# A change to a kernel

A Trainium2 kernel in raw Bass. Each change is traced through the code before it is run; then its result is given, and at the end why.

## The inputs

From the reference program:

~~~python
D_MODEL = 1024
BATCH = 1
SEQ = 512
DEPTH = 1
GRID_W = 64
CTX_LEN = 256
N_MIXERS = 2
N_CONV_LAYERS = (DEPTH + N_MIXERS - 1) // N_MIXERS
N_DELTA_LAYERS = DEPTH // N_MIXERS
CONV_WIDTH = 31
DN_HEADS = 8
DN_HEAD_DIM = D_MODEL // DN_HEADS
DN_SHORT_CONV = 5
DN_CHUNK = 64
N_DIRS = 2
DN_QKV = 3 * D_MODEL
DN_IN = 4 * D_MODEL + 2 * N_DIRS * DN_HEADS
FFN_HIDDEN = 4 * D_MODEL
EPS = 1e-6
DEPTH_2 = 2
N_DIFF_HEADS = 6
DIFF_HEAD_DIM = 64
DIFF_V_DIM = 2 * DIFF_HEAD_DIM
N_FOURIER_GROUPS = 4
FOURIER_GROUP_DIM = 64
ATTN_QK_W = N_DIFF_HEADS * 2 * DIFF_HEAD_DIM
ATTN_V_W = N_DIFF_HEADS * DIFF_V_DIM
FOURIER_W = N_FOURIER_GROUPS * FOURIER_GROUP_DIM
EVEN_IN_W = 2 * ATTN_QK_W + ATTN_V_W + FOURIER_W
EVEN_MIX_W = ATTN_V_W + FOURIER_W
CONV_K = 3
N_EXPERTS = 16
EC_CAPACITY_FACTOR = 2
D_EXPERT = 1024
ROPE_BASE = 10000.0
Q_BLOCK = 128
N_EVEN = (DEPTH_2 + 1) // 2
N_ODD = DEPTH_2 // 2
_drawn_inputs = setup_inputs
def setup_inputs(seed=0):
    out = dict(first_inputs(seed))
    for name, value in second_inputs(seed + 1).items():
        if name != "x":
            out[name + "_2"] = value
    return out
def setup_inputs(seed=0):
    import zlib
    import numpy as np
    out = dict(_drawn_inputs(seed))
    spreads = {}
    factors = {'norm1_g': 8.0,
     'norm2_g': 4.751,
     'conv_b_pw1': 8.0,
     'conv_b_dw': 6.403,
     'conv_ln_g': 8.0,
     'conv_ln_b': 8.0,
     'conv_b_pw2': 6.919,
     'norm_mix_2': 4.344,
     'norm_ffn_2': 5.709,
     'attn_q_norm_2': 8.0,
     'attn_k_norm_2': 8.0,
     'lam_q2_2': 3.125,
     'lam_k2_2': 2.686,
     'attn_subln_2': 8.0}
    for name, (base, spread) in spreads.items():
        noise = np.random.default_rng([zlib.crc32(name.encode()), seed]).standard_normal(out[name].shape)
        drawn = base * np.exp(spread * noise) if base else spread * noise
        out[name] = __import__('jax').numpy.asarray(drawn.astype(out[name].dtype))
    for name, factor in factors.items():
        out[name] = (out[name] * factor).astype(out[name].dtype)
    return out
~~~

## The kernel

This version passes the check below. Parts that the changes do not touch are left out, as marked.

~~~python
from contextlib import ExitStack
import numpy as np
import concourse.bass as bass
from concourse import mybir
F32 = mybir.dt.float32
ALU = mybir.AluOpType
ACT = mybir.ActivationFunctionType
AX = mybir.AxisListType
P = 128
D = 1024
DT = D // P
N = 512
# ... lines 13 to 15 left out
NK = N + NC
SEGS = 8
SEG = 64
TAPS = 31
PAD = TAPS // 2
SHIFTS = 4
ROUNDS = (TAPS + SHIFTS - 1) // SHIFTS
SEGP = SEG + SHIFTS * (ROUNDS - 1)
UREP = SHIFTS * SEGS * SEGP
HEADS = 6
HD = 64
QKW = HEADS * 2 * HD
E = 16
CAP = 2 * N // E
PAIRS = E // 2
# ... lines 31 to 39 stand in the diff
MOD_SUMS = {3: (3, 1), 4: (3, 2), 5: (4, 1), 6: (5, 1), 7: (6, 1), 8: (7, 1), 9: (8, 1)}
SUM_AFTER = {29: 3, 34: 4, 47: 5, 59: 6, 72: 7, 89: 8, 101: 9}
TURN_AFTER = {32: 3, 37: 4, 50: 5, 62: 6, 75: 7, 92: 8, 104: 9}
MLP_LOADS = [("w", 0), ("w", 1), ("mod", 0), ("mod", 1), ("w", 2), ("mod", 2), ("w", 3), ("mod", 3), ("w", 4), ("mod", 4),
             ("w", 5), ("mod", 5), ("mod", 6), ("mod", 7), ("w", 6), ("w", 7), ("mod", 8), ("mod", 9), ("mod", 10),
             ("mod", 11), ("w", 8), ("w", 9), ("mod", 12), ("mod", 13), ("mod", 14), ("w", 10), ("mod", 15), ("mod", 16),
# ... lines 46 to 49 left out
W2_STEPS = [(30, 30), (30, 2)]
BLK = DT * N
COL = {}
_at = 0
for _n, _w in (
    ("c", 8), ("c2", 8), ("cctx", 8), ("norm1_g", 8), ("norm2_g", 8), ("final_g", 8), ("b_pw1", 16), ("b_dw", 8),
# ... lines 56 to 66 stand in the diff
               ("iota", CAP), ("stack", 32), ("cos", N), ("sin", N)):
    KCOL[_n] = (_at, _w)
    _at += _w
KW = _at
K_FIRST = KCOL["rope"][0]
K_LAST = KCOL["cos"][0]
def constants():
    k = np.zeros((P, KW), np.float32)
    def put(name, a):
        at, w = KCOL[name]
# ... lines 77 to 88 left out
    put("dft_d", np.hstack([np.kron(np.eye(2), f(ang) / 8.0) for f in (np.cos, np.sin)]))
# ... lines 90 to 93 left out
    put("cos", np.cos(ang.astype(np.float64)))
# ... lines 95 to 100 left out
    wave_c, wave_s = np.cos(ang) / np.sqrt(N), np.sin(ang) / np.sqrt(N)
# ... lines 102 to 105 left out
def block_kernel(nc, A, out):
# ... lines 107 to 112 left out
    def tiles(engines):
        t0 = len(tile_by)
        tile_by.extend(engines)
        return t0
    def add(src, release, slot=None):
# ... lines 118 to 124 left out
                    ("mod_row", rnd + 1)) for b in range(4)]
    T_X = tiles(["dve"] * 8)
    T_V = tiles(["dve"])
    B_MOD = {0: add_mod(0)}
    T_PW1, T_CV, B_PW1 = {}, {}, {}
    for j in range(DT):
# ... lines 131 to 139 stand in the diff
                       ("tile_done", T_PW1[2 * b + 1] + 2))
    B_MOD[1] = add_mod(1)
    B_MOD[2] = add_mod(2)
    T_PW2 = tiles(["act"] * 8)
    B_PW2 = [add(blk(A["conv_w_pw2"][0], 0, b * N), ("tile_done", T_PW2 + 4 * b + 4)) for b in range(2)]
    T_W1, T_W2 = {}, {}
    for half in range(2):
        T_W1[half] = tiles(["dve", "act", "dve", "dve"] * 4)
        T_W2[half] = tiles(["dve"] * 8)
# ... lines 149 to 163 left out
    T_C = tiles(["act"] * 4)
# ... lines 165 to 172 left out
    for b, order in enumerate(IN_ORDER):
        for kind, i in order:
            if (kind, i) == ("w", NT + CT - 1):
                T_F1 = tiles(["dve", "dve", "act"])
            t = tiles(["dve" if kind == "f" else "act"])
# ... lines 178 to 181 left out
    T_F2 = tiles(["dve"] * 2)
    B_CS = add(A["dft_n"].rearrange("k p n -> p k n"), ("tile_done", T_F2 + 2), 5)
    T_WO = tiles(["dve"] * 8)
# ... lines 185 to 190 left out
    def add_route(layer):
        T_LG[layer] = tiles(["dve"])
        T_H[layer] = [tiles(["act"]) for m in range(2)]
        T_AFF[layer] = tiles(["dve"])
        T_H[layer] += [tiles(["act"]) for m in range(2, 8)]
        T_POS[layer] = tiles(["dve"])
    add_route(0)
    for part, half in UNITS:
        T_U.append(tiles(["dve", "act" if part == 1 else "dve", "dve", "dve"]))
        add(blk(A["conv_w_in_2"][0], 0, part * D + half * N), ("tile_done", T_U[-1] + 4))
    T_OO = tiles(["dve"] * 8)
# ... lines 202 to 204 left out
    T_OUT = tiles(["dve"] * 8)
# ... lines 206 to 212 left out
    for n, (src, slot) in enumerate(stream):
# ... lines 214 to 227 left out
    with ExitStack() as ctx:
        def sb(name, shape, dt=F32):
            return ctx.enter_context(nc.sbuf_tensor(name, shape, dt))
        S = {}
# ... lines 232 to 234 left out
        psum = ctx.enter_context(nc.psum_tensor("psum", [P, 8, 512], F32))
        STAT, MISC = 6, 7
        SCATTER = (6, 7, 4)
        ring = sb("ring", [P, RING * BLK])
        xT = sb("xT", [P, DT, N])
# ... lines 240 to 246 stand in the diff
        modv = sb("modv", [P, 4, 48])
        gain = sb("gain", [P, 8, DT])
        gain1 = sb("gain1", [P, DT])
        sq = sb("sq", [P, 2, N])
        rms = sb("rms", [P, N])
        rstd = sb("rstd", [P, N])
        tmp = sb("tmp", [P, 2, N])
        eps = sb("eps", [P, 1])
        n_tok = sb("n_tok", [P, 2, NT])
        ntok = sb("ntok", [P, 48])
        one = sb("one", [P, 1])
        gqk = sb("gqk", [P, 3])
        lam_in = sb("lam_in", [P, 4, HD])
        lam_pr = sb("lam_pr", [P, HD])
        lam = sb("lam", [P, 6])
        rw = sb("rw", [P, 2, DT, E])
        small = sb("small", [P, 32])
        logits = sb("logits", [P, NT, E])
        aff = sb("aff", [P, NT, E])
        pos = sb("pos", [P, NT, E])
        top8 = sb("top8", [E, 8])
        def const(name):
            at, w = KCOL[name]
            return K[:, at:at + w]
        ident, cos, sin = const("ident"), const("cos"), const("sin")
# ... lines 272 to 283 left out
        def carve(base, at, *shape):
            n = int(np.prod(shape))
            v = base[:, at:at + n]
            if len(shape) == 2:
                v = v.rearrange("p (a b) -> p a b", a=shape[0])
            if len(shape) == 3:
                v = v.rearrange("p (a b c) -> p a b c", a=shape[0], b=shape[1])
            return v
# ... lines 292 to 296 left out
        affine_rows = carve(raw_flat, 32, 4, 2, 4)
        vec_rows = carve(arena, 2 * UREP, 6, P)
        hT_flat = hT[:, :, :].rearrange("p a b -> p (a b)")
        x_tok = hT[:, :, :].rearrange("p a b -> p (a b)").rearrange("p (t d) -> p t d", t=NT)
        urep = [carve(arena, b * UREP, SHIFTS, SEGS, SEGP) for b in range(2)]
        cv = carve(arena, 2 * UREP, DT, N)
# ... lines 303 to 308 stand in the diff
        ctx_tok = carve(ring, 0, CT, D)
        t1, t2, t4 = ([carve(ring, 2048 * m + 1024 * kq, 4, H) for kq in range(2)] for m in range(3))
        t3_h = t1[1]
        mlp_sum = [carve(ring, 6144 + 1024 * m, 4, H) for m in range(2)] + [carve(arena, 8192 + 1024 * m, 4, H) for m in range(2)]
        late_sq = [tmp[:, 0, :], tmp[:, 1, :], rstd[:, :]]
        um = carve(K, KCOL["cos"][0], 2, H)
# ... lines 315 to 347 left out
        hsum4 = carve(K, KCOL["cos"][0], 4, H)
# ... lines 349 to 362 left out
        landed = [sem(f"landed{i}") for i in range(RING)]
        down_landed = sem("down_landed")
        for name in (
            "vec_in", "taps_in", "x_in", "ctx_in", "const_in", "const_rest", "small_in", "stored",
            "tile_done", "act_free", "dve_free", "act_link", "dve_link", "pool_link", "pads_zero",
            "tap_pad", "taps_ready", "c_silu", "mod_part", "w2_half", "mod_row",
# ... lines 369 to 375 stand in the diff
            "scores", "score_half", "neg_max", "probs", "sum_sq", "attn_ready", "attn_turned", "aT_sb", "pv_done", "o_in", "o_stat", "o_ms",
            "o_rms", "o_inv", "o_wide", "o_ready",
            "router_gain", "affine_in", "router_shift", "logit_parts", "logit_parts_sb", "shift_sb", "logits_ready", "soft_exp", "aff_ready", "pos_ready", "upto_in", "left_ready", "left_turned", "chosen",
            "hot_ready", "gsel_ready", "gathered", "xs_act", "xs_dve", "gselT_done", "gselT_sb",
            "gate_half", "up_half", "down_half", "down_first", "down_second", "gate_done", "up_done", "down_done", "sil_ready", "a_ready", "aT_done", "aT_act", "aT_dve",
            "y_act", "y_dve", "scattered", "acc_added",
# ... lines 382 to 385 left out
        def emptied(t0):
            return lambda j: (FREE[tile_free[t0 + j][0]], tile_free[t0 + j][1])
# ... lines 388 to 421 left out
        def rows(eng, dst, src, landing="vec_in"):
            eng.dma_start(dst, src).then_inc(S[landing], 16)
        block = ctx.enter_context(nc.Block())
        @block.sync
        def _(sp):
            def load(n):
# ... lines 428 to 431 left out
                if isinstance(src, list):
                    for m, dst in enumerate(slot_like(slot, src)):
                        sp.dma_start(dst, src[m]).then_inc(landed[slot], 16)
# ... lines 435 to 507 left out
                sp.wait_ge(S["up_half"], 2 * last + 2)
                for k0, k1, done in DOWN_PIECES:
                    load_piece(PAIRS - 1, 5, down, 1, k0, k1, done)
            def load_taps():
                for g in range(ROUNDS):
                    n = min(SHIFTS, TAPS - SHIFTS * g)
# ... lines 514 to 521 stand in the diff
                for m, name in enumerate(("lam_q1_2", "lam_k1_2", "lam_q2_2", "lam_k2_2")):
                    sp.dma_start(lam_in[:, m, :], A[name][0].partition_broadcast(P)).then_inc(S["small_in"], 16)
                for layer in range(2):
                    sp.dma_start(rw[:, layer, :, :], A["router_w_2"][layer].rearrange("(k p) e -> p k e", p=P))\
                        .then_inc(S["small_in"], 16)
            sp.dma_start(x_tok[:, :, :], A["x"][0].rearrange("(t p) d -> p t d", p=P)).then_inc(S["x_in"], 16)
            sp.dma_start(K[:, 0:K_FIRST], A["const_k"][:, 0:K_FIRST]).then_inc(S["const_in"], 16)
            for n in range(FIRST):
                load(n)
                if n == 4:
                    sp.dma_start(K[:, K_FIRST:K_LAST], A["const_k"][:, K_FIRST:K_LAST]).then_inc(S["const_rest"], 16)
# ... lines 533 to 535 left out
                if n == B_IN[1]:
# ... lines 537 to 539 left out
                    sp.wait_ge(*emptied(T_W2[1])(7))
                    sp.dma_start(K[:, K_LAST:KW], A["const_k"][:, K_LAST:KW]).then_inc(S["rope_in"], 16)
# ... lines 542 to 552 left out
            for t in range(NT):
                sp.wait_ge(*emptied(T_OUT)(NT + t))
# ... lines 555 to 557 left out
        def _(pool):
            link_n = [0]
            def link(ins):
                link_n[0] += 1
                ins.then_inc(S["pool_link"], 1)
                pool.wait_ge(S["pool_link"], link_n[0])
# ... lines 564 to 567 left out
            def mod_bias(rnd):
                a, r = divmod(rnd, 3)
                pool.wait_ge(S["mod_raw_ready"], rnd + 1 if rnd < 3 else rnd + 2)
                bias = vecT[:, COL[f"b_mod{a}"] + 16 * r:COL[f"b_mod{a}"] + 16 * r + 16]
                slots = [1, 2] if rnd == 3 else [(0, 1, 3)[a]]
                for m, v in enumerate(slots):
# ... lines 574 to 576 left out
                    else:
                        link(ins)
                pool.wait_ge(S["mod_ready"], rnd + 1)
            def sum_squares(n, heads=False):
                for j in range(1, SUMMED[n]):
                    g = DT * n + j - (DT - SUMMED[MIX1] if n > MIX1 else 0)
                    pool.wait_ge(S["sq_ready"], g + 1)
                    if j == 1:
# ... lines 585 to 589 left out
                        pool.tensor_tensor(rms[:, :], sq[:, 0, :], sq[:, 1, :], ALU.add).then_inc(S["sq_used"], 2)
                    else:
                        pool.tensor_tensor(rms[:, :], rms[:, :], sq[:, g % 2, :], ALU.add).then_inc(S["sq_used"], 1)
                    pool.wait_ge(S["sq_used"], g + 1)
            made = []
            def make_gain(n, v, part, g):
                if made:
                    pool.wait_ge(S["gains"], made[-1])
                link(pool.tensor_scalar(gain1[:, :], modv[:, v, part:part + 8], 1.0, None, ALU.add))
                made.append(len(made) + 1)
                pool.tensor_tensor(gain[:, n, :], gain1[:, :], vecT[:, COL[g[0]] + g[1]:COL[g[0]] + g[1] + 8],
# ... lines 601 to 603 left out
            final_g = vecT[:, COL["final_g"]:COL["final_g"] + 8]
            pool.wait_ge(S["const_in"], 16)
            pool.tensor_copy(feature_w[:, :, 0], const("ones_d")[:, 0:DT]).then_inc(S["feature_w"], 1)
            pool.tensor_tensor(feature_w[:, :, 1], final_g, final_g, ALU.mult).then_inc(S["feature_w"], 1)
            pool.wait_ge(S["feature_w"], 2)
            pool.tensor_tensor(feature_w[:, :, 1], feature_w[:, :, 1], feature_w[:, :, 0], ALU.mult).then_inc(S["feature_w"], 1)
# ... lines 610 to 616 stand in the diff
                    pool.wait_ge(*emptied(T_TAPS)(0))
# ... lines 618 to 623 stand in the diff
            pool.tensor_tensor(gain[:, 7, :], modv[:, 0, 16:24], vecT[:, COL["b_pw2"]:COL["b_pw2"] + 8], ALU.mult)\
                .then_inc(S["gains"], 1)
            make_gain(1, 0, 32, ("norm2_g", 0))
            sum_squares(NORM2)
            for rnd in range(3, 9):
                mod_bias(rnd)
# ... lines 630 to 641 left out
            for layer in range(2):
                for m, v in enumerate((gain[:, ROUTE_GAIN[layer], :], modv[:, ROUTE_MOD[layer], 24:32])):
# ... lines 644 to 669 left out
        def _(act):
            for name, at in (("c", 0), ("c_2", 8), ("norm2_g", 32), ("norm1_g", 24), ("conv_b_pw1", 48),
                             ("conv_b_dw", 64), ("conv_ln_g", 72), ("conv_ln_b", 80), ("conv_b_pw2", 88)):
                w = A[name].shape[1] // P
                rows(act, vec_rows[at:at + w, 0, :], A[name][0].rearrange("(r p) -> r p", p=P))
            for name, at in (("c_ctx_2", 16), ("final_g", 40)):
                rows(act, vec_rows[at:at + 8, 0, :], A[name].rearrange("(r p) -> r p", p=P))
            for name, at in (("norm_mix_2", 96), ("norm_ffn_2", 112)):
                rows(act, vec_rows[at:at + 16, 0, :], A[name].rearrange("l (r p) -> (l r) p", p=P))
            rows(act, vec_rows[0:48, 1, :], A["b_mod"][0].rearrange("(r p) -> r p", p=P))
            rows(act, vec_rows[48:96, 1, :], A["ada_b_2"][0].rearrange("(r p) -> r p", p=P))
            rows(act, vec_rows[96:120, 1, :], A["conv_w_2"][0].rearrange("k (r p) -> (k r) p", p=P))
            for m, name in enumerate(("attn_q_norm_2", "attn_k_norm_2")):
                for half in range(2):
                    rows(act, vec_rows[120 + m:121 + m, 1, half * HD:(half + 1) * HD], A[name])
            rows(act, vec_rows[122:123, 1, :], A["attn_subln_2"])
            link_n = [0]
            def link(ins):
                link_n[0] += 1
                ins.then_inc(S["act_link"], 1)
                act.wait_ge(S["act_link"], link_n[0])
# ... lines 691 to 697 left out
            def root(n, width=N):
# ... lines 699 to 701 left out
                act.activation(rms[:, 0:width], psum[:, STAT, 0:width], ACT.Sqrt, bias=eps[:, 0:1])\
                    .then_inc(S["rms_ready"], 1)
# ... lines 704 to 707 left out
            def token_root(n):
# ... lines 709 to 712 left out
                act.activation(n_tok[:, 0, :], psum[:, STAT, 0:NT], ACT.Sqrt, bias=eps[:, 0:1])\
                    .then_inc(S["rms_ready"], 1)
            def shift_halves(n, bias):
                for at, (j, half) in enumerate(HALF_ORDER):
# ... lines 717 to 719 left out
            def shift(n, dst, bias, func=ACT.Identity):
                for j in range(DT):
                    act.wait_ge(S["scaled"], DT * SCALES[n] + j + 1)
                    act.activation(dst[:, j, :], dst[:, j, :], func, bias=bias[:, j:j + 1]).then_inc(S["h_ready"], 1)
# ... lines 724 to 735 left out
            squares(NORM1, xT, emptied(T_X))
            root(NORM1)
            act.wait_ge(*emptied(T_V)(0))
            act.activation(cpad[:, :, 0:3], vecT[:, 0:24].rearrange("p (i k) -> p k i", i=3), ACT.Silu)\
# ... lines 740 to 742 left out
            act.wait_ge(S["mod_ready"], 1)
            shift(NORM1, hT, modv[:, 0, 0:8])
            def pw1(j):
                for m, dst in enumerate((glu_s, glu_a)):
                    t = T_PW1[j] + m
# ... lines 748 to 755 stand in the diff
            def spread(m):
                u = urep[m % 2]
                act.wait_ge(S["u_base"], m + 1)
                for r in (2, 3):
                    for c in range(SHIFTS):
                        ins = act.activation(u[32 * r:32 * r + 32, c, :, PAD - r:PAD - r + SEG],
                                             u[0:32, c, :, PAD:PAD + SEG], ACT.Copy)
                ins.then_inc(S["u_spread"], 1)
            def conv_out(j):
                t = T_CV[j]
# ... lines 766 to 778 stand in the diff
            mod_turned(1)
            act.wait_ge(S["mean_done"], 1)
            act.activation(tmp[:, 0, :], psum[:, STAT, :], ACT.Copy).then_inc(S["mean_sb"], 1)
            squares(LN, cv, lambda j: (S["centered"], j + 1))
            root(LN)
            shift(LN, hT, vecT[:, COL["ln_b"]:COL["ln_b"] + 8], ACT.Silu)
# ... lines 785 to 810 left out
            def hid_square(dst, src, freed=None):
                ins = act.activation(dst, src, ACT.Relu)
                if freed is None:
                    link(ins)
# ... lines 815 to 817 left out
                act.activation(dst, dst, ACT.Square).then_inc(S["hid_ready"], 1)
            for half in range(2):
                for v in range(4):
# ... lines 821 to 829 left out
                    hid_square(hid[:, 4 * v:4 * v + 2, 0:H], bank_pair(t + 1), emptied(t + 1)(0))
                    mods_before(at + 6.2)
                    act.wait_ge(*emptied(t + 2)(0))
# ... lines 833 to 835 left out
                    act.wait_ge(*emptied(t + 3)(0))
# ... lines 837 to 843 left out
            def x_square(dst, tile, lo, n, weighted):
                src = xT[:, tile:tile + n, lo:lo + (H if n == 2 else N)]
                if n == 1:
                    ins = act.activation(dst, xT[:, tile, :], ACT.Square,
                                         scale=vecT[:, COL["final_g"] + tile:COL["final_g"] + tile + 1] if weighted else 1.0)
                elif not weighted:
                    ins = act.activation(dst.rearrange("p (i n) -> p i n", i=2), src, ACT.Square)
                else:
                    for i in range(2):
                        ins = act.activation(dst[:, H * i:H * i + H], src[:, i, :], ACT.Square,
                                             scale=vecT[:, COL["final_g"] + tile + i:COL["final_g"] + tile + i + 1])
                ins.then_inc(S["x_sq"], 1)
            act.wait_ge(*emptied(T_W2[1])(3))
# ... lines 857 to 871 left out
            act.wait_ge(*emptied(T_W2[1])(5))
# ... lines 873 to 878 left out
            act.wait_ge(*emptied(T_W2[1])(7))
# ... lines 880 to 904 left out
            def unit_root(u):
# ... lines 906 to 909 left out
                act.activation(rms[:, 0:w], psum[:, STAT, 0:w], ACT.Sqrt, bias=eps[:, 0:1]).then_inc(S["qk_rms"], 1)
            u = 0
            for b, kind, i, t in in_tiles:
# ... lines 913 to 917 left out
                elif kind in "vw":
# ... lines 919 to 927 left out
                    if kind == "v":
                        dst, src = vtok[:, i, 0:N], psum[:, t % 6, :]
                    else:
                        dst, src = vtok[:, i, N:QKW], psum[:, t % 6, 0:QKW - N]
                    act.activation(dst, src, ACT.Copy).then_inc(FREE["act"], 1)
# ... lines 933 to 984 left out
            squares(FFN0, xT, emptied(T_WO), js=range(DT - 1))
            logit_parts(0)
            squares(FFN0, xT, emptied(T_WO), js=[DT - 1])
            def softmax(layer):
                act.wait_ge(S["sq_used"], DT * ROUTED[layer] + DT - (DT - SUMMED[MIX1] if layer else 0))
                act.activation(tok[:, 0, :], psum[:, STAT, 0:NT], ACT.Sqrt, bias=eps[:, 0:1]).then_inc(S["rms_ready"], 1)
# ... lines 991 to 993 left out
                for m, t in enumerate(T_H[layer]):
# ... lines 995 to 1043 left out
            for u, (part, half) in enumerate(UNITS):
                t = T_U[u]
                act.wait_ge(S["part_done"], 3 * u + 1)
                if u:
                    act.wait_ge(*emptied(T_U[u - 1])(0))
# ... lines 1049 to 1054 left out
            squares(FFN1, xT, emptied(T_OO), js=range(DT - 1))
            logit_parts(1)
            squares(FFN1, xT, emptied(T_OO), js=[DT - 1])
# ... lines 1058 to 1060 left out
        def _(pe):
# ... lines 1062 to 1074 left out
            def turn_tile(t, parts, ready=None):
                bank = begin(t)
                if ready is not None:
                    pe.wait_ge(*ready)
                for m, (src, p) in enumerate(parts):
                    w = src.shape[-1]
                    ins = pe.transpose(bank[0:w, m * P:m * P + p], src, ident[0:p, 0:p])
                ins.then_inc(S["tile_done"], 1)
            def norm_stat(n, width=N, js=range(DT)):
                for j in js:
                    if n and j == 0:
                        pe.wait_ge(S["rms_ready"], n)
# ... lines 1087 to 1096 left out
            def token_stat(n, part):
                g = DT * n + DT - 1 - (DT - SUMMED[MIX1] if n > MIX1 else 0)
                if part == 0:
                    pe.wait_ge(S["rms_ready"], n)
                    pe.wait_ge(S["sq_used"], g)
                    token_sums(rms[:, :], True, False)
# ... lines 1103 to 1105 left out
            def late_stat():
                pe.wait_ge(S["rms_ready"], MIX1)
                for m, src in enumerate(late_sq):
# ... lines 1109 to 1111 left out
                token_sums(rms[:, :], False, True).then_inc(S["n_ms"], 1)
# ... lines 1113 to 1120 left out
            def raw_logits(layer, js):
# ... lines 1122 to 1125 left out
                pe.wait_ge(*emptied((T_WO, T_OO)[layer])(js[-1]))
# ... lines 1127 to 1132 left out
            def join_logits(layer, part):
# ... lines 1134 to 1137 left out
                else:
                    pe.wait_ge(*emptied((T_WO, T_OO)[layer])(DT - 1))
# ... lines 1140 to 1149 left out
            def x_stat(src, tile, tts, w, last=False):
                for m, tt in enumerate(tts):
# ... lines 1152 to 1182 left out
            def mod_gemv(rnd):
                if rnd == 0:
                    pe.wait_ge(S["c_silu"], 1)
                else:
                    pe.wait_ge(S["mod_raw_ready"], rnd)
                for k in range(DT):
                    if k % 2 == 0:
                        w = arrived(pe, B_MOD[rnd][k // 2])
                    for q in range(4):
                        ins = pe.matmul(psum[32 * q:32 * q + 32, MISC, :], cpad[:, k, :], w[:, k % 2, q * N:(q + 1) * N],
                                        start=k == 0, stop=k == DT - 1, skip_group_check=True)
                ins.then_inc(S["mod_row"], 1)
# ... lines 1195 to 1211 left out
            for j in range(DT):
                turn_tile(T_X + j, [(x_tok[:, t, j * P:(j + 1) * P], P) for t in range(NT)])
            norm_stat(NORM1)
            pe.wait_ge(S["vec_in"], 16 * N_VEC)
            turn_tile(T_V, [(vec_rows[0:VEC_ROWS[g], g, :], VEC_ROWS[g]) for g in (0, 1)])
            mod_gemv(0)
            mod_turn(0)
            def pw1(j):
                w = arrived(pe, B_PW1[j // 2])
                for m in range(2):
                    t = T_PW1[j] + m
                    begin(t)
                    dense(t, w[m], (j % 2) * P, lambda k: hT[:, k, :], DT,
                          ready=("h_ready", 0) if j == 0 and m == 0 else None).then_inc(S["tile_done"], 1)
            def conv(j):
                t, m = T_CV[j], PE_CONV.index(j)
                u = urep[m % 2]
                bank = begin(t).rearrange("p (s w) -> p s w", s=SEGS)
                pe.wait_ge(S["taps_ready"], m + 1)
                pe.wait_ge(S["u_ready"], m + 1)
                pe.wait_ge(S["u_spread"], m + 1)
                for g in range(ROUNDS):
                    for c in range(SHIFTS):
                        ins = pe.matmul(bank[32 * c:32 * c + 32, :, :], taps[m % 2][:, g, c, :],
                                        u[:, c, :, SHIFTS * g:SHIFTS * g + SEG], start=g == 0, stop=g == ROUNDS - 1,
                                        skip_group_check=True)
                ins.then_inc(S["tile_done"], 1)
# ... lines 1239 to 1263 stand in the diff
            conv_mean(6)
            conv_mean(7).then_inc(S["mean_done"], 1)
            pe.wait_ge(S["mean_sb"], 1)
            norm_stat(LN)
            mod_gemv(2)
# ... lines 1269 to 1385 left out
            pe.wait_ge(S["rms_ready"], NORM2 + 1)
# ... lines 1387 to 1449 left out
            for b, kind, i, t in in_tiles:
# ... lines 1451 to 1458 left out
                elif kind == "c":
                    pe.wait_ge(*emptied(T_C)(3))
# ... lines 1461 to 1473 left out
                elif kind == "v" and i < 2:
# ... lines 1475 to 1479 left out
                elif kind == "v" and i == 2:
# ... lines 1481 to 1483 left out
            for m in range(3):
                pe.wait_ge(*emptied(T_F1)(m))
# ... lines 1486 to 1514 left out
            def attn_turn(it, part):
# ... lines 1516 to 1519 left out
                elif it % 2 == 0:
                    pe.wait_ge(S["aT_sb"], 2 * it + 1)
                elif it > 1:
# ... lines 1523 to 1611 left out
            def route(layer):
                for m in range(8):
                    if m == 2:
                        turn_tile(T_AFF[layer], [(aff[:, tt, :], P) for tt in range(NT)],
                                  ready=(S["aff_ready"], layer + 1))
                    half, tt = divmod(m, NT)
                    turn_tile(T_H[layer][m], [(xT[:, 4 * half + j, tt * P:(tt + 1) * P], P) for j in range(4)])
# ... lines 1619 to 1634 left out
            def experts(layer):
# ... lines 1636 to 1639 left out
                def weights(i, m, h):
                    ws = []
                    for e in range(2):
# ... lines 1643 to 1645 left out
                        elif (m + h, e) == (1, 0):
# ... lines 1647 to 1652 left out
                def product_step(ws, bank, src, h, nh, ks):
                    for k in ks:
                        for e, (_, _, w) in enumerate(ws):
# ... lines 1656 to 1659 left out
                def by_expert(i, bank, m, src, name, second=None):
                    for h in range(2):
                        if h and second is not None:
                            pe.wait_ge(*second)
                        for e, (landing, value, w) in enumerate(weights(i, m, h)):
# ... lines 1665 to 1816 left out
            for m in range(8):
# ... lines 1818 to 1820 left out
                turn_tile(T_OUT + m, [(xT[:, 4 * half + j, tt * P:(tt + 1) * P], P) for j in range(4)])
        @block.vector
        def _(dve):
            link_n = [0]
            def link(ins):
                link_n[0] += 1
                ins.then_inc(S["dve_link"], 1)
                dve.wait_ge(S["dve_link"], link_n[0])
            def scale(n, src, dst, gains, width=N, made=0):
                if n:
                    dve.wait_ge(S["scaled"], DT * SCALES[n])
                dve.wait_ge(S["rms_ready"], n + 1)
                link(dve.reciprocal(rstd[:, 0:width], rms[:, 0:width]))
                if made:
                    dve.wait_ge(S["gains"], made)
                for j in range(DT):
                    ins = dve.scalar_tensor_tensor(out=dst[:, j, :], in0=src[:, j, :], scalar=gains[:, j:j + 1],
                                                   in1=rstd[:, 0:width], op0=ALU.mult, op1=ALU.mult)
                    ins.then_inc(S["scaled"], 1)
            def token_inverse(n):
                dve.wait_ge(S["rms_ready"], n + 1)
# ... lines 1842 to 1867 left out
            def vec(name, off=0):
                return vecT[:, COL[name] + off:COL[name] + off + 8]
# ... lines 1870 to 1873 left out
            dve.memset(vec_rows[96:128, 4, 96:128], 0.0).then_inc(S["tap_pad"], 1)
# ... lines 1875 to 1880 left out
            dve.tensor_copy(vecT[:, 0:P + VEC_ROWS[1]], psum[:, T_V % 6, 0:P + VEC_ROWS[1]]).then_inc(FREE["dve"], 1)
            dve.wait_ge(*emptied(T_V)(0))
            dve.tensor_scalar(gqk[:, 0:1], vecT[:, COL["q_g"]:COL["q_g"] + 1], HD ** -0.5, None, ALU.mult)
            dve.tensor_copy(gqk[:, 1:2], vecT[:, COL["k_g"]:COL["k_g"] + 1])
            link(dve.tensor_scalar(gqk[:, 2:3], vecT[:, COL["subln"]:COL["subln"] + 1], 1.0 - LAM_INIT, None, ALU.mult))
            scale(NORM1, xT, hT, gain[:, 0, :], made=1)
            def glu(j):
                m = PE_CONV.index(j)
                u = urep[m % 2]
                dve.wait_ge(*emptied(T_PW1[j])(1))
                if m >= 2:
                    dve.wait_ge(S["tile_done"], T_CV[PE_CONV[m - 2]] + 1)
                elif m == 0:
                    dve.wait_ge(S["pads_zero"], 4)
                for r in (0, 1):
                    for c in range(SHIFTS):
                        a, s = (x[32 * c:32 * c + 32, j % 2, :].rearrange("p (s w) -> p s w", s=SEGS)
                                for x in (glu_a, glu_s))
                        ins = dve.tensor_tensor(u[32 * r:32 * r + 32, c, :, PAD - r:PAD - r + SEG], a, s, ALU.mult)
# ... lines 1900 to 1905 stand in the diff
                                       glu_s[:, j % 2, :].rearrange("p (s w) -> p s w", s=SEGS), ALU.mult))
                acc = cv[:, j, :].rearrange("p (s w) -> p s w", s=SEGS)
                for k in range(TAPS):
                    at = COL[f"w_own{m}"] + k
                    w, u = vecT[:, at:at + 1], upad[:, :, k:k + SEG]
                    if k == 0:
                        ins = dve.tensor_scalar(acc, u, w, vecT[:, COL["b_dw"] + j:COL["b_dw"] + j + 1], ALU.mult,
                                                ALU.add).then_inc(S["u_own"], 1)
                        dve.wait_ge(S["u_own"], m + 1)
                    else:
                        ins = dve.scalar_tensor_tensor(out=acc, in0=u, scalar=w, in1=acc, op0=ALU.mult, op1=ALU.add)
                        if k < TAPS - 1:
                            link(ins)
                ins.then_inc(S["conv_done"], 1)
            dve.wait_ge(S["tile_done"], T_TAPS + 1)
            for g in range(2, 6):
                w = VEC_ROWS[g]
                ins = dve.tensor_copy(vecT[:, g * P:g * P + w], psum[:, T_TAPS % 6, (g - 2) * P:(g - 2) * P + w])
                if g < 5:
                    link(ins)
            ins.then_inc(FREE["dve"], 1)
            dve.wait_ge(*emptied(T_TAPS)(0))
            link(dve.memset(upad[:, :, 0:PAD], 0.0))
            link(dve.memset(upad[:, :, PAD + SEG:UPAD], 0.0))
# ... lines 1930 to 1936 stand in the diff
                dve.tensor_tensor(cv[:, j, :], cv[:, j, :], tmp[:, 0, :], ALU.subtract).then_inc(S["centered"], 1)
            dve.wait_ge(S["centered"], DT)
            scale(LN, cv, hT, vec("ln_g"))
            for j in range(DT):
                dve.wait_ge(FREE["act"], tile_free[T_PW2 + j][1])
                dve.tensor_tensor(xT[:, j, :], xT[:, j, :], tmp[:, j % 2, :], ALU.add).then_inc(S["x_pw2"], 1)
# ... lines 1943 to 1956 left out
            def mod_step(x):
# ... lines 1958 to 1962 left out
                k, n, acc = x % 8, B_MOD[rnd][q], mod_acc(s, q)
                w, c = arrived(dve, n)[:, k, :], cpad[:, k, MOD_SUMS[s][1]:MOD_SUMS[s][1] + 1]
                if k == 0:
# ... lines 1966 to 1969 left out
                    link(dve.tensor_scalar(acc, w, c, None, ALU.mult))
                    return
                ins = dve.scalar_tensor_tensor(out=acc, in0=w, scalar=c, in1=acc, op0=ALU.mult, op1=ALU.add)
                if k < 7:
                    link(ins)
                elif s != 3:
# ... lines 1976 to 1981 left out
            def act_sums(tsum, b11, b21, b12, b22, dst, which):
                for m in which:
                    if m > 1:
                        dve.wait_ge(S["mlp_tsum"], tsum[1 if m < 4 else 2])
                    out_, a, b = ((dst[0], b12, b11), (dst[1], b22, dst[0]), (dst[2], b22, b12), (dst[3], b21, dst[1]))[m - 1]
# ... lines 1987 to 1995 left out
            def gated_to_x(value, at, lo, incs=(None, None)):
                for i in range(2):
# ... lines 1998 to 2002 left out
                    elif i:
                        link(ins)
# ... lines 2005 to 2008 left out
            def w1_outputs(half, v):
# ... lines 2010 to 2035 left out
                dve.wait_ge(*emptied(t)(0))
# ... lines 2037 to 2049 left out
            def w2_outputs(half, nh):
# ... lines 2051 to 2072 left out
                dve.wait_ge(*emptied(t)(0))
# ... lines 2074 to 2092 left out
                dve.wait_ge(*emptied(t + 2)(0))
# ... lines 2094 to 2130 left out
            link(dve.tensor_tensor(lam[:, 4:5], lam[:, 3:4], lam[:, 2:3], ALU.subtract))
            link(dve.tensor_scalar(lam[:, 5:6], lam[:, 4:5], -LAM_INIT, None, ALU.add))
            def unit_norm(u):
# ... lines 2134 to 2136 left out
                link(dve.reciprocal(rstd[:, 0:w], rms[:, 0:w]))
                g = gqk[:, 0:1] if kind == "q" else gqk[:, 1:2]
                dst = kT[:, i, N:NK] if kind == "c" else qs[:, u % 4, :]
                dve.scalar_tensor_tensor(out=dst, in0=qs[:, u % 4, 0:w], scalar=g, in1=rstd[:, 0:w], op0=ALU.mult,
# ... lines 2141 to 2144 left out
            def unit_done(u):
# ... lines 2146 to 2149 left out
                dst = qT[:, i, :] if kind == "q" else kT[:, i, 0:N]
                b = rot[0] % 2
                rot[0] += 1
                dve.tensor_tensor(t_cos[:, b, :], qs[:, u % 4, :], cos, ALU.mult)
                dve.wait_ge(S["qk_rot"], rot[0])
                link(dve.tensor_tensor(t_sin[:, b, :], psum[:, MISC, :], sin, ALU.mult))
                dve.tensor_tensor(dst, t_cos[:, b, :], t_sin[:, b, :], ALU.add).then_inc(S["qk_done"], 1)
# ... lines 2157 to 2163 left out
            for j in range(DT):
                dve.scalar_tensor_tensor(out=xT[:, j, :], in0=xT[:, j, :], scalar=vecT[:, COL["final_g"] + j:COL["final_g"] + j + 1],
# ... lines 2166 to 2200 left out
            def combine(it):
# ... lines 2202 to 2205 left out
                link(dve.reciprocal(r1, s1))
                link(dve.tensor_scalar(w, r1, s0, lam[:, 5:6], ALU.mult, ALU.mult))
# ... lines 2208 to 2232 left out
            def route_all(layer):
# ... lines 2234 to 2237 left out
                dve.wait_ge(S["rms_ready"], ROUTED[layer] + 1)
                link(dve.reciprocal(tok[:, 1, :], tok[:, 0, :]))
                dve.wait_ge(S["tile_done"], T_LG[layer] + 1)
                dve.tensor_tensor(lt, ps, wide(tok[:, 1, :]), ALU.mult).then_inc(FREE["dve"], 1)
                dve.wait_ge(*emptied(T_LG[layer])(0))
                link(dve.tensor_tensor(lt, lt, rw_shift[:, layer, :].unsqueeze(1).to_broadcast([P, NT, E]), ALU.add))
                link(dve.tensor_reduce(small[:, 16:20], lt, AX.X, ALU.max))
                dve.tensor_tensor(lt, lt, wide(small[:, 16:20]), ALU.subtract).then_inc(S["logits_ready"], 1)
                dve.wait_ge(S["soft_exp"], layer + 1)
                link(dve.tensor_reduce(small[:, 20:24], aff[:, :, :], AX.X, ALU.add))
                link(dve.reciprocal(small[:, 24:28], small[:, 20:24]))
# ... lines 2249 to 2252 left out
                for r in range(CAP // 8):
                    src = left[:, :] if r else psum[0:E, t % 6, :]
                    link(dve.max(top8[:, :], src))
                    ins = dve.match_replace(left[:, :], top8[:, :], src, -1.0)
                    if r == 0:
                        ins.then_inc(FREE["dve"], 1)
                        dve.wait_ge(*emptied(t)(0))
                    elif r < CAP // 8 - 1:
                        link(ins)
# ... lines 2262 to 2276 left out
                dve.wait_ge(*emptied(t)(0))
# ... lines 2278 to 2367 left out
            def shortconv(half):
                for i in range(4):
                    acc = mixed[:, 4 * half + i, :]
                    for k in range(3):
                        at = COL["w_conv3"] + 8 * k + 4 * half + i
                        w, z = vecT[:, at:at + 1], zpad[:, i, k:k + N]
                        if k == 0:
                            link(dve.tensor_scalar(acc, z, w, None, ALU.mult))
                        else:
                            link(dve.scalar_tensor_tensor(out=acc, in0=z, scalar=w, in1=acc, op0=ALU.mult, op1=ALU.add))
            def unit_out(u):
# ... lines 2379 to 2394 left out
                if part != 1:
                    link(fold(z22, u3_sb))
# ... lines 2397 to 2404 left out
                if part != 1:
                    dve.wait_ge(FREE["dve"], tile_free[t + 2][1])
                    link(fold(z21, u3_sb))
# ... lines 2408 to 2410 left out
                if part != 1:
# ... lines 2412 to 2415 left out
                    else:
                        link(ins)
# ... lines 2418 to 2422 left out
            link(dve.memset(zpad[:, :, 0:1], 0.0))
            link(dve.memset(zpad[:, :, N + 1:N + 2], 0.0))
# ... lines 2425 to 2458 left out
~~~

## The check

Each version is built for the chip and then run in the instruction-level simulator with its race detector on. The run must end, and the outputs must be finite and agree with the reference within bounds. A version can fail by a data race, a semaphore race, a deadlock, NaN or inf, wrong values, a read of memory that it has not written, or a refusal by the build. The simulator fills memory that was never written with NaN and refuses most reads of bytes that still belong to an earlier tile. The race detector takes semaphore waits and drains, with what follows from them, as order. Queue order serves between TensorE's matmuls and transposes, except in the row-tile case below; on another engine it does not order a compute instruction's write after an earlier compute instruction's read, whatever the distance. It also counts as data races, when nothing orders them, two engines on one PSUM bank and 32-partition quadrant, reads included; two matmuls from different row tiles of one tiling mode into one bank and quadrant; and two Pool instructions in which different Q7 cores both read or both write the same 16 partitions, the cores being counted from each operand's start partition. A wait on an engine's compute instruction covers its earlier compute instructions. Most reads of SBUF or PSUM bytes last written under another tensor's name are refused, padding included.

## Change 1, to the kernel above

~~~diff
--- before.py
+++ after.py
@@ -31,9 +31,10 @@
 H = N // 2
 EPS = 1e-6
 N_VEC = 21
-N_TAPS = 12
-PE_CONV = (0, 2, 4, 6, 7)
-DVE_CONV = (1, 3, 5)
+N_TAPS = 13
+PE_CONV = (3, 5, 6, 7)
+DVE_CONV = (0, 2, 4)
+POOL_CONV = (1,)
 UPAD = SEG + TAPS - 1
 LAM_INIT = 0.2
 RING = 6
@@ -56,11 +57,11 @@
     ("ln_g", 8), ("ln_b", 8), ("b_pw2", 8), ("mix_g", 16), ("ffn_g", 16),
     ("b_mod0", 48), ("b_mod1", 48), ("w_conv3", 24), ("q_g", 1), ("k_g", 1), ("subln", 1), ("to_next_row", 5),
     ("b_mod2", 48), ("w_own0", TAPS), ("w_own1", TAPS), ("to_next_block", 18),
-    ("w_dw", ROUNDS * 32), ("w_own2", TAPS),
+    ("w_dw", ROUNDS * 32), ("w_own2", TAPS), ("w_own3", TAPS),
 ):
     COL[_n] = _at
     _at += _w
-VEC_ROWS = [128, 123, 48 + 2 * TAPS, 128, 128, TAPS]
+VEC_ROWS = [128, 123, 48 + 2 * TAPS, 128, 128, 2 * TAPS]
 KCOL = {}
 _at = 0
 for _n, _w in (("ident", 128), ("ones_d", 128), ("ones_v", 128), ("ones_h", 128), ("rope", 128), ("dft_d", 256),
@@ -131,9 +132,10 @@
         T_PW1[j] = tiles(["act"] * 2)
         if j == 0:
             T_TAPS = tiles(["dve"])
-        if j % 2:
-            T_CV[j - 1] = tiles(["act"])
-    T_CV[DT - 1] = tiles(["act"])
+        if j == 5:
+            T_CV[3] = tiles(["act"])
+    for j in (5, 6, 7):
+        T_CV[j] = tiles(["act"])
     pw1_rows = A["conv_w_pw1"][0].rearrange("(k p) n -> p k n", p=P)
     for b in range(4):
         B_PW1[b] = add([pw1_rows[:, :, 256 * b + D * (1 - m):256 * b + D * (1 - m) + 256] for m in range(2)],
@@ -240,7 +242,7 @@
         hT = sb("hT", [P, DT, N])
         arena = sb("arena", [P, 12288])
         K = sb("K", [P, KW])
-        vecT = sb("vecT", [P, 5 * P + TAPS])
+        vecT = sb("vecT", [P, 5 * P + 2 * TAPS])
         cpad = sb("cpad", [P, DT, 32])
         mod_rows = sb("mod_rows", [P, N])
         mod_raw = sb("mod_raw", [P, 9, 2, 16])
@@ -303,6 +305,8 @@
         taps = [buf[:, :, :].rearrange("p a b -> p (a b)").rearrange("p (g c i) -> p g c i", g=ROUNDS, c=SHIFTS)
                 for buf in (sq, tmp)]
         upad = carve(arena, 2 * UREP + (DT - 1) * N, SEGS, UPAD)
+        upad_pool = carve(K, KCOL["cos"][0], SEGS, UPAD)
+        tap_u = carve(rms, 0, SEGS, SEG)
         glu_a = carve(arena, 10240, 2, N)
         glu_s = carve(arena, 11264, 2, N)
         hid = carve(arena, 0, 16, N)
@@ -369,7 +373,7 @@
             "mod_row_sb", "mod_turned", "mod_raw_ready", "mod_ready",
             "sq_ready", "sq_used", "rms_ready", "scaled", "h_ready",
             "n_ms", "n_inv", "n_wide", "half_scaled", "half_ready", "late_sq",
-            "u_base", "u_ready", "u_spread", "u_own", "conv_done", "mean_done", "mean_sb", "centered",
+            "u_base", "u_ready", "u_spread", "u_own", "u_pool", "conv_done", "conv_pool", "mean_done", "mean_sb", "centered",
             "x_pw2", "gains", "hid_ready", "mlp_wsum", "mlp_wsum4", "mlp_tsum", "mlp_part", "mlp_m1", "mlp_read",
             "x_mlp", "rope_in", "f_folded", "feature_w", "x_sq", "x_sq_used", "x_ms", "x_ms_sb", "x_rms", "x_inv", "x_wide", "x_scaled", "c_ms", "c_rms", "c_inv", "ctx_scaled", "ctx_ready", "lam_sum", "lam_exp", "qk_in",
             "qk_stat", "qk_rms", "qk_normed", "qk_rot", "qk_done",
@@ -514,8 +518,8 @@
                     rows(sp, vec_rows[32 * (g % 4):32 * (g % 4) + 32, 3 + g // 4, 0:32 * n]
                          .rearrange("q (k i) -> q k i", k=n),
                          A["conv_w_dw"][0][SHIFTS * g:SHIFTS * g + n].rearrange("k (q i) -> q k i", i=32), "taps_in")
-                for m, j in enumerate(DVE_CONV):
-                    dst = vec_rows[0:TAPS, 5, :] if m == 2 else vec_rows[48 + TAPS * m:48 + TAPS * (m + 1), 2, :]
+                for m, j in enumerate(DVE_CONV + POOL_CONV):
+                    dst = vec_rows[TAPS * (m - 2):TAPS * (m - 1), 5, :] if m >= 2 else vec_rows[48 + TAPS * m:48 + TAPS * (m + 1), 2, :]
                     rows(sp, dst, A["conv_w_dw"][0][:, j * P:(j + 1) * P], "taps_in")
                 rows(sp, vec_rows[0:48, 2, :], A["ada_b_2"][1].rearrange("(r p) -> r p", p=P), "taps_in")
             def load_small():
@@ -610,7 +614,8 @@
             stack = const("stack").unsqueeze(1).unsqueeze(1).to_broadcast([P, ROUNDS, SHIFTS, 32])
             w_dw = vecT[:, COL["w_dw"]:COL["w_dw"] + ROUNDS * 32].rearrange("p (g q) -> p g q", g=ROUNDS)
             pool.wait_ge(S["const_rest"], 16)
-            for m, j in enumerate(PE_CONV):
+            def spread_taps(m):
+                j = PE_CONV[m]
                 if m >= 2:
                     pool.wait_ge(S["tile_done"], T_CV[PE_CONV[m - 2]] + 1)
                 elif m == 0:
@@ -618,6 +623,33 @@
                     pool.wait_ge(S["sq_used"], DT)
                 w = w_dw[:, :, SHIFTS * j:SHIFTS * j + SHIFTS].unsqueeze(3).to_broadcast([P, ROUNDS, SHIFTS, 32])
                 pool.tensor_tensor(taps[m % 2], stack, w, ALU.mult).then_inc(S["taps_ready"], 1)
+            def pool_conv(m):
+                j = POOL_CONV[m]
+                pool.wait_ge(*emptied(T_PW1[j])(1))
+                link(pool.tensor_tensor(upad_pool[:, :, PAD:PAD + SEG],
+                                        glu_a[:, j % 2, :].rearrange("p (s w) -> p s w", s=SEGS),
+                                        glu_s[:, j % 2, :].rearrange("p (s w) -> p s w", s=SEGS), ALU.mult))
+                acc = cv[:, j, :].rearrange("p (s w) -> p s w", s=SEGS)
+                for k in range(TAPS):
+                    at = COL[f"w_own{len(DVE_CONV) + m}"] + k
+                    w, u = vecT[:, at:at + 1], upad_pool[:, :, k:k + SEG]
+                    if k == 0:
+                        ins = pool.tensor_scalar(acc, u, w, vecT[:, COL["b_dw"] + j:COL["b_dw"] + j + 1], ALU.mult,
+                                                 ALU.add).then_inc(S["u_pool"], 1)
+                        pool.wait_ge(S["u_pool"], m + 1)
+                    else:
+                        link(pool.tensor_scalar(tap_u, u, w, None, ALU.mult))
+                        ins = pool.tensor_tensor(acc, acc, tap_u, ALU.add)
+                        if k < TAPS - 1:
+                            link(ins)
+                ins.then_inc(S["conv_pool"], 1)
+            link(pool.memset(upad_pool[:, :, 0:PAD], 0.0))
+            link(pool.memset(upad_pool[:, :, PAD + SEG:UPAD], 0.0))
+            spread_taps(0)
+            spread_taps(1)
+            pool_conv(0)
+            spread_taps(2)
+            spread_taps(3)
             mod_bias(1)
             mod_bias(2)
             made.append(len(made) + 1)
@@ -748,8 +780,10 @@
                     act.wait_ge(S["tile_done"], t + 1)
                     if j - 2 in PE_CONV:
                         act.wait_ge(S["u_ready"], PE_CONV.index(j - 2) + 1)
-                    elif j >= 2:
+                    elif j - 2 in DVE_CONV:
                         act.wait_ge(S["u_own"], DVE_CONV.index(j - 2) + 1)
+                    elif j - 2 in POOL_CONV:
+                        act.wait_ge(S["u_pool"], POOL_CONV.index(j - 2) + 1)
                     col = COL["b_pw1"] + (8 if m == 0 else 0) + j
                     act.activation(dst[:, j % 2, :], psum[:, t % 6, :], ACT.Sigmoid if m == 0 else ACT.Identity,
                                    bias=vecT[:, col:col + 1]).then_inc(FREE["act"], 1)
@@ -766,13 +800,18 @@
                 act.wait_ge(S["tile_done"], t + 1)
                 act.activation(cv[:, j, :], psum[:, t % 6, :], ACT.Identity,
                                bias=vecT[:, COL["b_dw"] + j:COL["b_dw"] + j + 1]).then_inc(FREE["act"], 1)
-            for m in range(4):
-                pw1(2 * m)
-                spread(m)
-                pw1(2 * m + 1)
-                conv_out(2 * m)
-                if m == 3:
-                    spread(4)
+            for j in range(5):
+                pw1(j)
+            spread(0)
+            pw1(5)
+            conv_out(3)
+            pw1(6)
+            spread(1)
+            spread(2)
+            pw1(7)
+            conv_out(5)
+            spread(3)
+            conv_out(6)
             mod_row(1)
             act.wait_ge(S["conv_done"], len(DVE_CONV))
             conv_out(DT - 1)
@@ -1239,25 +1278,32 @@
             def conv_mean(j):
                 if j in PE_CONV:
                     pe.wait_ge(*emptied(T_CV[j])(0))
+                elif j in POOL_CONV:
+                    pe.wait_ge(S["conv_pool"], POOL_CONV.index(j) + 1)
                 else:
                     pe.wait_ge(S["conv_done"], DVE_CONV.index(j) + 1)
                 return pe.matmul(psum[:, STAT, :], const("ones_d"), cv[:, j, :], start=j == 0, stop=j == DT - 1)
-            for m in range(4):
-                pw1(2 * m)
-                if m == 0:
-                    pe.wait_ge(S["taps_in"], 16 * N_TAPS)
-                    pe.wait_ge(S["tap_pad"], 1)
-                    turn_tile(T_TAPS, [(vec_rows[0:VEC_ROWS[g], g, :], VEC_ROWS[g]) for g in range(2, 6)])
-                if m == 2:
-                    pe.wait_ge(S["rms_ready"], 1)
-                if m >= 2:
-                    conv_mean(2 * m - 3)
-                pw1(2 * m + 1)
-                conv(2 * m)
-                if m == 3:
-                    mod_gemv(1)
-                if m:
-                    conv_mean(2 * m - 2)
+            pw1(0)
+            pe.wait_ge(S["taps_in"], 16 * N_TAPS)
+            pe.wait_ge(S["tap_pad"], 1)
+            turn_tile(T_TAPS, [(vec_rows[0:VEC_ROWS[g], g, :], VEC_ROWS[g]) for g in range(2, 6)])
+            pw1(1)
+            pw1(2)
+            pw1(3)
+            pe.wait_ge(S["rms_ready"], 1)
+            conv_mean(0)
+            pw1(4)
+            pw1(5)
+            conv_mean(2)
+            conv(3)
+            pw1(6)
+            pw1(7)
+            conv_mean(1)
+            conv(5)
+            conv_mean(3)
+            conv(6)
+            conv_mean(4)
+            mod_gemv(1)
             conv_mean(5)
             conv(7)
             mod_turn(1)
@@ -1900,6 +1946,8 @@
                     ins.then_inc(S["u_ready" if r else "u_base"], 1)
             def own_conv(j):
                 m = DVE_CONV.index(j)
+                if m:
+                    dve.wait_ge(S["conv_done"], m)
                 dve.wait_ge(*emptied(T_PW1[j])(1))
                 link(dve.tensor_tensor(upad[:, :, PAD:PAD + SEG],
                                        glu_a[:, j % 2, :].rearrange("p (s w) -> p s w", s=SEGS),
@@ -1930,7 +1978,7 @@
             for j in range(DT):
                 if j in PE_CONV:
                     glu(j)
-                else:
+                elif j in DVE_CONV:
                     own_conv(j)
             dve.wait_ge(S["mean_sb"], 1)
             for j in range(DT):
~~~

### Trace

1. The hunks, in order.
 - N_TAPS goes from 12 to 13. PE_CONV becomes (3,5,6,7), DVE_CONV (0,2,4), POOL_CONV (1,).
 - COL gains "w_own3", and VEC_ROWS[5] becomes 62.
 - The tile list places T_CV[3] after T_PW1[5], and T_CV[5], [6], [7] at the end.
 - vecT becomes [P, 702].
 - New views: upad_pool in K at the "cos" columns, tap_u in rms.
 - New semaphores: u_pool, conv_pool.
 - load_taps sends a fourth set of tap rows into vec_rows row 5.
 - Pool: spread_taps becomes a function; pool_conv and two memsets are new.
 - ACT pw1 gets a u_pool branch, and its call order is rewritten.
 - PE conv_mean gets a conv_pool branch, and its order is rewritten.
 - DVE own_conv gets a conv_done wait, and its loop skips j=1.

2. Tap loads. The increments are 8 rounds + 4 own sets + 1 ada row = 13, so `16 * N_TAPS` = 208 is exact. For m=2 the destination is rows 0:31 of row 5; for m=3 it is `TAPS * (m - 2)` = 31 to 62. Columns: 128 + 128 + 110 + 18 = 384, then w_dw 256 gives 640, w_own2 ends at 671 and w_own3 at 702. The turn of row 5 is [62,128] to [128,62] at PSUM columns 384:446 of a 512-column bank, and the DVE copy takes 62 columns to 640:702. The weights match their layers: j=0,2,4 use w_own0..2, and pool_conv uses `w_own{3 + 0}`, loaded from j=1.

3. Tile order, counted from T_PW1[0]=0: TAPS 2, pw1(1) 3-4, (2) 5-6, (3) 7-8, (4) 9-10, (5) 11-12, CV3 13, (6) 14-15, (7) 16-17, CV5 18, CV6 19, CV7 20. PE issues pw1(0), taps, pw1(1..5), conv(3), pw1(6), pw1(7), conv(5), (6), (7): the same order. ACT empties pw1 0..5, CV3, pw1 6, 7, CV5, CV6, CV7: the same order for FREE["act"].

4. Can the four engines deadlock? DVE runs own(0), own(2), glu(3), own(4), glu(5), glu(6), glu(7).
 - ACT pw1(2) needs u_own 1, pw1(3) u_pool 1, pw1(4) u_own 2. Each is given by work on tiles already emptied.
 - spread(0) needs u_base 1 from glu(3), which needs only pw1(3). pw1(5) needs u_ready 1 from that glu.
 - conv_out(3) needs conv(3). PE has passed pw1(5) and conv_mean(2) (conv_done 2) by then.
 - pw1(6) needs u_own 3, from own(4). spread(1) needs glu(5). spread(2) needs glu(6), which waits on tile T_CV[3] and on pw1(6), earlier on ACT.
 - pw1(7) needs u_ready 2. conv(5) needs taps_ready 2 and u_spread 2. spread(3) needs glu(7), which waits on T_CV[5], already issued.
 - conv(6) needs taps_ready 3. spread_taps(2) waits on T_CV[3] after pool_conv, whose only tile need is pw1(1).
 - conv(7) needs taps_ready 4, behind T_CV[5].
 - A bank is reused six tiles later: tile 17 needs 11, tile 20 needs 14, and ACT reaches both without the later tile.
 No cycle appears.

5. Pool's weights. pool_conv reads vecT, which DVE writes. spread_taps(0) comes first on Pool, and `pool.wait_ge(*emptied(T_TAPS)(0))` stands in its m == 0 branch. DVE links the copies and increments FREE on the last, so columns 671:702 and b_dw are ordered.

6. cv[0] and cv[1] against vec_rows. cv starts at arena 5888; vec_rows covers 5888:6656, so it meets cv[0] (5888:6400) and part of cv[1] (6400:6912). Could Pool overwrite row 5 before PE turns it? pool_conv waits on T_PW1[1], whose matmuls PE issues after the taps turn; TensorE completes in program order. DVE's write to cv[0] follows `dve.wait_ge(S["tile_done"], T_TAPS + 1)`. Both overlaps are closed, and the tensor name is arena throughout.

7. upad_pool. 8 × 94 = 752 columns inside the 1024 of cos and sin. The early DMA ends at K_LAST = KCOL["cos"][0], and the late one waits on T_W2[1]. The pads are memset and linked, and the product fills 15:79, so taps k=0..30 read columns 0:94, all written. Later users (um, hsum4) have left-out lines, but they come behind the mean, which waits for conv_pool.

8. tap_u is 512 columns of rms. Is rms still being read? DVE's reciprocal is linked before `scaled`, which leads to h_ready, pw1 and FREE["act"], on which Pool waits. The next printed writer, root(LN), follows mean_done, and conv_mean(1) waits for conv_pool. Within the loop the multiply is linked, the add reads tap_u and is linked, and only then does the next multiply write; k=0 waits on u_pool. The last add feeds conv_pool.

9. Legality on Pool. All operands start at partition 0, in SBUF and fp32, so each Q7 core keeps its own 16 partitions. The Trainium skill allows no PSUM operand to GpSimd, and none is given. tensor_scalar takes [P,1] scalars; the Trainium skill does not say that GpSimd refuses them.

10. glu buffers and urep. Slot 1: pw1(3) waits for u_pool, incremented after the linked product had read j=1. pw1(5) and pw1(7) wait for u_ready 1 and 2. Slot 0 follows u_own 1, 2, 3. urep[0] is reused at m=2 behind conv(3), urep[1] at m=3 behind conv(5); each conv had waited for its spread. taps[0] and taps[1] are rewritten behind the same tiles.

11. upad overlaps cv[7] (9472:9984). conv_out(7) is behind conv_done 3. The new `dve.wait_ge(S["conv_done"], m)` orders the product's write after the last read of upad by the preceding conv; own(2) would otherwise directly follow own(0).

12. The mean accumulates in bank 6 in the order 0,2,1,3,4,5,6,7: start on 0, stop on 7. The first matmul follows rms_ready 1, so ACT has read the bank. By the Trainium skill's PSUM page a first matmul clears only its own bank's bits; mod_gemv(1) in bank 7 and the convs in banks 0-5 leave the sums alone. conv(7)'s taps in tmp are read before mean_done, after which ACT writes tmp.

13. Space and shifts. vecT grows by 124 bytes. The tensors come to 212,164 bytes against about 212,992. The tile count before T_PW2 falls from 22 to 21, so later banks move by one; code using `t % 6` follows, and the lines with fixed banks are left out.

14. Weighing. No printed line fails. The riskiest new access is Pool's write of tap_u over rms, closed by the wait on T_PW1[1] before it and by conv_pool in conv_mean(1) after it. What remains is unseen: the fixed banks. A pass is the forecast.

Verdict before the run: it passes the check (chance of passing: 81 in 100).

### Result

The version passed the check. It also gave the right result on a Trainium2 chip.

## Why change 1 passed

A near version failed with a data race:

~~~text
RaceCondition: Single-core race (core 0)
WRITE(arena) without proper synchronization with prior op READ(arena) which is DVE instruction #60, but this WRITE is only synchronized with DVE instructions through #59.
[cut]
~~~

From that version to this one:

~~~diff
--- before.py
+++ after.py
@@ -1947,4 +1947,6 @@
             def own_conv(j):
                 m = DVE_CONV.index(j)
+                if m:
+                    dve.wait_ge(S["conv_done"], m)
                 dve.wait_ge(*emptied(T_PW1[j])(1))
                 link(dve.tensor_tensor(upad[:, :, PAD:PAD + SEG],
~~~

One place to break is `upad`, the DVE padded buffer in `arena` that `own_conv` refills for each layer. The last tap of a conv reads `upad` with no `link`; it only increments `conv_done`. With `DVE_CONV = (0, 2, 4)` and j=1 moved to Pool, own_conv(2) follows own_conv(0) directly on DVE. Its other wait, on `T_PW1[2]`, leads through ACT only to `u_own` 1, the first tap of own_conv(0).

The near version lacks `dve.wait_ge(S["conv_done"], m)`, and its message fits: DVE read #60, likely the last tap of own_conv(0), is uncovered while the chain of links reaches #59. The write is likely the next product into `upad`. The rule comes from the check: queue order on DVE does not order a write after an earlier read.

In the kernel before the change, `glu(2)` ran between own_conv(1) and own_conv(3). ACT's `spread(1)` waited on its `u_base` 2 before `pw1(3)`, and own_conv(3) waited on `T_PW1[3]`, so the last tap was covered.

In the new order `spread(0)` comes after `pw1(4)`, so own_conv(4) needs the added wait too. Whether the missing wait would harm a chip was not run.

The trace in hindsight. The forecast was right. Step 11 decided it: it named the added `conv_done` wait and the direct succession of own(0) and own(2), which the near version's message bears out. Step 14 ranked `tap_u` over `rms` as riskier. One detail of step 4 is false: glu(3) does not need only pw1(3), since its m == 0 branch also waits on `pads_zero` 4, whose increments are in left-out lines; the conclusion that there is no cycle held.

Steps 7, 8 and 13 rested partly on left-out lines: later users of the "cos" columns, unprinted writers of `rms`, and the fixed banks. Step 9 left open whether GpSimd takes the `[P,1]` scalars. The simulator pass settles these doubts for the check; the right result on the chip shows that the build fits and that Pool's operands work there.

To carry over. When convolutions are moved between engines or reordered, check each refill of a shared scratch buffer against the last unlinked read by the previous user on the same engine. Find which cross-engine wait used to cover that read and whether the new order still has it.
